# A change to a kernel

A Trainium2 kernel in raw Bass. Each change is traced through the code before it is run; then its result is given, and at the end why.

## The inputs

From the reference program:

~~~python
D_MODEL = 1024
BATCH = 1
SEQ = 512
DEPTH = 4
N_MIXERS = 3
EPS = 1e-6
CHUNK = 128
A_WIDTH = 2 * D_MODEL
A_GROUPS = 8
A_GROUP_DIM = A_WIDTH // A_GROUPS
HEAD_DIM = 128
B_HEADS = D_MODEL // HEAD_DIM
B_PATTERNS = ((128, 1), (512, 4), (2048, 16))
N_B_GROUPS = len(B_PATTERNS)
B_WIDTH = B_HEADS * HEAD_DIM
B_IN_WIDTH = 3 * N_B_GROUPS * B_WIDTH + B_WIDTH
ROPE_DIM = HEAD_DIM // 4
ROPE_THETA = 500000.0
POOL_SIZES = (2, 4, 8, 16)
N_POOL = len(POOL_SIZES)
C_WIDTH = 2 * D_MODEL
C_GROUP = C_WIDTH // N_POOL
N_A = (DEPTH + 2) // 3
N_B = (DEPTH + 1) // 3
N_C = DEPTH // 3
DEPTH_2 = 2
GRID_W = 64
CTX_LEN = 256
N_LAYERS_A = (DEPTH_2 + 2) // N_MIXERS
N_LAYERS_B = (DEPTH_2 + 1) // N_MIXERS
N_LAYERS_C = DEPTH_2 // N_MIXERS
N_MOD = 6
HEAD_DIM_2 = 64
N_HEADS = D_MODEL // (2 * HEAD_DIM_2)
V_HEAD_DIM = 2 * HEAD_DIM_2
Q_BLOCK = 128
ROPE_THETA_2 = 10000.0
D_FF = 4 * D_MODEL
HYENA_EMB_DIM = 33
HYENA_FILTER_ORDER = 64
HYENA_SHORT_WIDTH = 3
CONV_WIDTH = 31
def setup_inputs(seed=0):
    out = dict(first_inputs(seed))
    for name, value in second_inputs(seed + 1).items():
        if name != "x":
            out[name + "_2"] = value
    return out
def setup_inputs(seed=0):
    import zlib
    import numpy as np
    out = dict(_drawn_inputs(seed))
    spreads = {}
    factors = {'b_q_gain': 7.577,
     'b_k_gain': 6.677,
     'norm_mix_pre_2': 3.272,
     'norm_mix_post_2': 4.014,
     'norm_mlp_pre_2': 3.641,
     'norm_mlp_post_2': 4.183,
     'attn_lambda_2': 8.0,
     'attn_subln_2': 7.015,
     'hy_b_in_2': 5.621,
     'hy_b_short_2': 6.767,
     'hy_filt_freq_2': 5.085,
     'hy_b_out_2': 8.0}
    for name, (base, spread) in spreads.items():
        noise = np.random.default_rng([zlib.crc32(name.encode()), seed]).standard_normal(out[name].shape)
        drawn = base * np.exp(spread * noise) if base else spread * noise
        out[name] = jnp.asarray(drawn.astype(out[name].dtype))
    for name, factor in factors.items():
        out[name] = (out[name] * factor).astype(out[name].dtype)
    return out
~~~

## The kernel

This version passes the check below. Parts that the changes do not touch are left out, as marked.

~~~python
from contextlib import ExitStack
import numpy as np
import concourse.bass as bass
from concourse import mybir
F32 = mybir.dt.float32
F32R = mybir.dt.float32r
BF16 = mybir.dt.bfloat16
ALU = mybir.AluOpType
ACT = mybir.ActivationFunctionType
AX = mybir.AxisListType
P = 128
S = 512
D = 1024
KD = D // P
TT = S // P
CTX = 256
CT = CTX // P
AW = 2 * D
DFF = 4 * D
# ... lines 20 to 24 left out
    def __init__(self, ctr, const, levels, back=0):
        self.ctr, self.const, self.levels, self.back = ctr, const, levels, back
class Counter:
    def __init__(self, sem, step, start=0):
        self.sem, self.step, self.const = sem, step, start
class Loop:
    def __init__(self, i, n, per, start, table):
        self.i, self.n, self.per, self.start, self.table = i, n, per, start, table
        self.seen = set()
class Program:
    def __init__(self, nc, sem):
        self.nc, self.sem = nc, sem
        self.eng = {"pe": nc.tensor, "act": nc.scalar, "dve": nc.vector, "pool": nc.gpsimd, "sp": nc.sync}
# ... lines 38 to 43 stand in the diff
        self.names = {}
        self.dry = 0
        self.drytab = None
    def credit(self):
        for n in ("pe", "act", "dve", "pool"):
            self.eng[n].sem_inc(self.ctr[n].sem, CREDIT)
    def dma_counter(self, name):
        self.ctr[name] = Counter(self.sem(name), 16)
        return name
    def emit(self, e, fn, ctr=None, name=None):
        c = self.ctr[ctr or e]
        if not self.dry:
            self.put_waits(e)
            fn(self.eng[e]).then_inc(c.sem, c.step)
        c.const += c.step
        m = Mark(c, c.const, tuple(self.loops))
        if name:
            self.name(name, m)
        return m
    def raw(self, e, fn):
        if not self.dry:
            self.put_waits(e)
            fn(self.eng[e])
    def name(self, name, m):
        self.names[name] = m
        if self.dry and self.drytab is not None:
            self.drytab[name] = (m.ctr, m.const - self.drystart[m.ctr])
        elif self.loops:
            self.loops[-1].seen.add(name)
    def last(self, name):
# ... lines 74 to 93 left out
    def wait(self, e, *marks):
        if self.dry:
            return
        for m in marks:
            if isinstance(m, str):
                m = self.last(m)
            if m is not None:
                self.asked[e].append((m.ctr, self.value(m), (m.levels, m.const - m.back)))
    def put_waits(self, e):
# ... lines 103 to 108 left out
        for (c, _), (_, v) in furthest.items():
# ... lines 110 to 113 left out
            self.eng[e].wait_ge(c.sem, v)
# ... lines 115 to 150 left out
    def A(self, fn, *waits, name=None):
        self.wait("act", *waits)
        return self.emit("act", fn, name=name)
    def pin(self, e):
        if not self.dry:
            self.put_waits(e)
            self.eng[e].sem_inc(self.pins, 1)
    def Adyn(self, fn, *waits, name=None):
        self.wait("act", *waits)
        self.pin("act")
        return self.emit("act", fn, name=name)
    def Vpin(self, fn, *waits, name=None):
        self.wait("dve", *waits)
        self.pin("dve")
        return self.emit("dve", fn, name=name)
    def V(self, fn, *waits, name=None):
        self.wait("dve", *waits)
        return self.emit("dve", fn, name=name)
    def G(self, fn, *waits, name=None):
        self.wait("pool", *waits)
        return self.emit("pool", fn, name=name)
    def T(self, fn, *waits, name=None):
        self.wait("pe", *waits)
        return self.emit("pe", fn, name=name)
# ... lines 175 to 189 left out
def build(nc, I, out):
    ctx = ExitStack()
    with ctx:
        def sem(name):
            return ctx.enter_context(nc.semaphore(name))
        def sb(name, shape, dt=F32, st=ctx):
            return st.enter_context(nc.sbuf_tensor(name, shape, dt))
        pr = Program(nc, sem)
        A, Ad, V, Vp, G, T = pr.A, pr.Adyn, pr.V, pr.Vpin, pr.G, pr.T
# ... lines 199 to 207 left out
        ones, ident = sb("ones", [P, P]), sb("ident", [P, P])
        NCOL = sum(r for pk in PACKS for _, r in pk)
        PK = sb("PK", [P, NCOL])
        mod = sb("mod", [P, 112])
        GC = sb("GC", [P, 2, 5, KD])
        sc2 = sb("sc2", [P, KD, 2])
        eps = sb("eps", [P, 2])
        acc = sb("acc", [P, S])
        rc = sb("rc", [P, 2, TT])
        rs = sb("rs", [P, 2, S])
        sq = sb("sq", [P, 2, S])
        tmp = sb("tmp", [P, 4, S])
        ps = [ctx.enter_context(nc.psum_tensor(f"ps{b}", [P, S], F32)) for b in range(4)]
        psx = ctx.enter_context(nc.psum_tensor("psx", [P, 4, S], F32))
# ... lines 222 to 233 left out
        with ExitStack() as over:
# ... lines 235 to 250 left out
            yt, = phase(("yt", [P, KD, S], F32))
# ... lines 252 to 266 left out
        pr.ctr["hi"] = Counter(sem("hi"), 1, CREDIT)
        pr.ctr["lo"] = Counter(sem("lo"), 1, CREDIT)
        pr.ctr["panels"] = Counter(None, 1, CREDIT)
        nc.scalar.sem_inc(pr.ctr["hi"].sem, CREDIT)
        nc.gpsimd.sem_inc(pr.ctr["lo"].sem, CREDIT)
# ... lines 272 to 283 left out
        def split_panel(s):
            c = pr.ctr[raw[s]]
            pr.wait("act", Mark(c, c.const, tuple(pr.loops), back=-16), "pe_slot%d" % s)
            mh = pr.emit("act", lambda e: e.activation(Wh[:, s, :], Wr[:, s, :], ACT.Copy), ctr="hi")
            pr.wait("pool", mh)
            pr.emit("pool", lambda e: e.tensor_tensor(Wl[:, s, :], Wr[:, s, :], Wh[:, s, :].bitcast(F32), ALU.subtract), ctr="lo")
        def panel(src, tiles, epis, more=True, pre=None, mid=None):
# ... lines 291 to 309 left out
        def tile_F(n, hi, lo, bank, ready=None, kt=KD, cols=S, width=None):
            def go(s):
                pr.wait("pe", "rel%d" % bank)
                m = None
                for k in range(kt):
# ... lines 315 to 320 left out
                    else:
                        m = pr.emit("pe", f)
                return m
            return go
        def tile_T(pair, hi, lo, bank, ready=None):
            def go(s):
                pr.wait("pe", "rel%d" % bank)
                m = None
                for j, t in enumerate(pair):
                    for k in range(KD):
                        if ready:
                            pr.wait("pe", ready(k))
                        f = mm3(ps[bank][:, j * 256:(j + 1) * 256], hi[:, k, t * P:(t + 1) * P], lo[:, k, t * P:(t + 1) * P],
# ... lines 334 to 336 left out
                        else:
                            m = pr.emit("pe", f)
                return m
            return go
        CARRY = [("pe", "rel0", "rel1", "rel2", "rel3"), ("act", "pe_slot0", "pe_slot1")]
        def ksrc(w, k0, n0):
            return w.rearrange("(k p) n -> p k n", p=P)[:, bass.ds(k0, KD), bass.ds(n0, 256)]
        def now(e):
            c = pr.ctr[e]
# ... lines 346 to 361 stand in the diff
                  m, "rc%d" % r)
            return V(lambda e: e.reciprocal(rc[:, r, 0:n], rc[:, r, 0:n]), m)
        def rms_spread(m, o, *waits, r=0, cols=S):
            pr.wait("pe", m, *waits)
            for t in range(cols // P):
                m = T(lambda e: e.matmul(o[:, t * P:(t + 1) * P], rc[:, r, t:t + 1].to_broadcast([P, P]), ident[:],
                                         start=True, stop=True), name="rc%d" % r)
            return m
# ... lines 370 to 373 left out
        for b in range(TT):
            ml = pr.emit("sp", lambda e: e.dma_start(stage[:, b, :], I["x"][0, b * P:(b + 1) * P, :]), ctr="ldx")
        m_x = ml
        m_id = pr.emit("act", lambda e: e.dma_start(ident[:], I["k_ident"]), ctr="ldi")
        for n, pk in enumerate(PACKS):
            r = 0
            for name, cnt in pk:
                ml = pr.emit("act", lambda e: e.dma_start(rows[r:r + cnt, n, :], flat_rows(I[name])), ctr="ldc")
                r += cnt
        m_c = ml
        V(lambda e: e.memset(ones[:], 1.0), name="ones")
        V(lambda e: e.memset(eps[:], EPS))
        V(lambda e: e.memset(acc[:], 0.0), name="acc")
        split_panel(0)
        pr.wait("pe", m_x, m_id, "ones")
        for k in range(KD):
            b = k % 4
            pr.wait("pe", "rel%d" % b)
            for t in range(TT):
                m = T(lambda e: e.transpose(ps[b][:, t * P:(t + 1) * P], stage[:, t, k * P:(k + 1) * P], ident[:]))
# ... lines 394 to 402 stand in the diff
            r = sum(c for _, c in pk)
            m = T(lambda e: e.transpose(psx[:, 0, off:off + r], rows[0:r, n, :], ident[0:r, 0:r]))
            off += r
        m = V(lambda e: e.tensor_copy(PK[:], psx[:, 0, 0:NCOL]), m, name="PK")
        pr.name("relx0", m)
# ... lines 408 to 436 stand in the diff
            while pend:
                fin(*pend.pop(0))
        def y_ready(k):
            return "y%d" % k
        def h_ready(k):
            return "h%d" % k
        def out_product(w, k0, final, hi=Yh, lo=Yl, last_panels=False):
            if final:
                m0 = V(lambda e: e.memset(acc[:], 0.0), "acc_read", name="accw")
            def body(i, last=False):
                def epi(b):
                    def go(m):
                        n = i * 4 + b
                        mx = V(lambda e: e.tensor_tensor(x[:, bass.ds(n, 1), :], x[:, bass.ds(n, 1), :],
                                                         ps[b][:].rearrange("p (a n) -> p a n", a=1), ALU.add),
                               m, name="rel%d" % b)
                        if final:
                            ms = Ad(lambda e: e.activation(sq[:, b % 2, :].rearrange("p (a n) -> p a n", a=1),
                                                           x[:, bass.ds(n, 1), :], ACT.Square), mx, "sqr%d" % (b % 2))
                            V(lambda e: e.tensor_tensor(acc[:], acc[:], sq[:, b % 2, :], ALU.add), ms, "accw", name="accw")
                            pr.name("sqr%d" % (b % 2), pr.names["accw"])
                    return go
                for j in range(2):
                    panel(ksrc(w, k0, i * 512 + j * 256),
                          [tile_F(0, hi, lo, 2 * j, y_ready), tile_F(1, hi, lo, 2 * j + 1, y_ready)],
                          [epi(2 * j), epi(2 * j + 1)])
            pr.loop(2, body, carry=CARRY + [("act", "sqr0", "sqr1"), ("dve", "accw")])
            pr.name("y_free", now("pe"))
            if final:
                pr.name("acc", pr.last("accw"))
        pr.dma_counter("modw0")
        pr.dma_counter("modw1")
        def mod_load(layer, nb, kp):
            src = I["w_mod_2"][layer].rearrange("(k p) n -> p k n", p=P)[:, 2 * kp:2 * kp + 2, bass.ds(nb * 512, 512)]
            pr.wait("act", "modr%d" % (kp % 2))
            pr.emit("act", lambda e: e.dma_start(modw[:, kp % 2, :, :], src), ctr="modw%d" % (kp % 2), name="modl%d" % (kp % 2))
        def mod_use(kp, accs):
            for r in range(2):
                k = 2 * kp + r
                for who, t, nm in accs:
                    w = modw[:, kp % 2, r, :]
                    if k == 0:
                        m = V(lambda e: e.tensor_scalar(t, w, sc2[:, k, who:who + 1], None, ALU.mult), "modl0", "sc2", nm, name=nm)
                    else:
# ... lines 481 to 493 stand in the diff
        def mixer_a(layer, j, summed=None, load_ahead=None):
            win, wout = I["a_w_in"][j], I["a_w_out"][j]
            wsr = vst[:].rearrange("p a n -> p (a n)").rearrange("p (g n) -> p g n", g=8)
            new_phase()
            m_ws = pr.emit("act", lambda e: e.dma_start(wsr, I["a_w_s"][j].rearrange("g i j -> i g j")), ctr="lda")
            m_ws = pr.emit("act", lambda e: e.dma_start(bA[:].rearrange("p g n -> p (g n)"),
                                                        I["a_b_s"][j].rearrange("g i -> (g i)").partition_broadcast(P)), ctr="lda")
            norm(lambda k: pc("norm_gain", layer * KD + k), free="h_free", summed=summed)
            m_cm = G(lambda e: e.affine_select(out=wsr, in_=wsr, compare_op=ALU.is_ge, fill=0.0, base=0,
                                               pattern=[[0, 8], [-1, P]], channel_multiplier=1), m_ws)
            V(lambda e: e.memset(ssA[:, 0:4], 0.0), name="ssA")
            pr.wait("pe", "sc2", "relx1")
            pr.wait("dve", m_ws)
            def v_body(i):
                def epi(q, pair, b):
                    def go(m):
                        for jj, t in enumerate(pair):
                            A(lambda e: e.activation(sq[:, jj, 0:256], ps[b][:, jj * 256:(jj + 1) * 256], ACT.Square,
                                                     accum_out=ssA[:, 4 + 4 * q + t:5 + 4 * q + t]),
                              m, "ssr%d" % q, "sqa%d" % jj, name="sqa%d" % jj)
                        for jj, t in enumerate(pair):
                            mv = V(lambda e: e.tensor_scalar(vA[:, t, bass.ds(i * 512 + q * 256, 256)],
                                                             ps[b][:, jj * 256:(jj + 1) * 256], 1.0, None, ALU.mult), "sqa1")
                        pr.name("rel%d" % b, mv)
                        if b % 2:
                            V(lambda e: e.tensor_tensor(ssA[:, 0:4], ssA[:, 0:4], ssA[:, 4 + 4 * q:8 + 4 * q], ALU.add),
                              "sqa1", "ssA", name="ssA")
                            pr.name("ssr%d" % q, pr.names["ssA"])
                    return go
                accs = [(0, macc[:], "mac0")] + ([(1, szA[:, 0, :], "mac1")] if j == 0 else [])
                for q in range(2):
                    panel(ksrc(win, 0, AW + i * 512 + q * 256),
                          [tile_T((0, 1), Ah, Al, 2 * q, h_ready), tile_T((2, 3), Ah, Al, 2 * q + 1, h_ready)],
# ... lines 527 to 533 stand in the diff
            for g in range(8):
                b = 2 + g // 4
                pr.wait("pe", "relx%d" % b)
                m = T(lambda e: e.transpose(psx[:, b, (g % 4) * P:(g % 4) * P + P], wsr[:, g, :], ident[:]))
                if g % 4 == 3:
                    m = V(lambda e: e.tensor_copy(wsT[:, g - 3:g + 1, :].rearrange("p g n -> p (g n)"), psx[:, b, :]), m,
# ... lines 540 to 542 left out
            m = A(lambda e: e.activation(ssA[:, 12:16], ssA[:, 0:4], ACT.Sqrt, bias=eps[:, 0:1], scale=1.0 / AW), "ssA")
            m_rv = V(lambda e: e.reciprocal(ssA[:, 12:16], ssA[:, 12:16]), m)
            rv = ssA[:, 12:16]
            for half in range(2):
                def body(i):
                    def epi_z(f):
                        def go(m):
                            A(lambda e: e.activation(szA[:, f, :], ps[f][:], ACT.Silu), m, "szr%d" % f, name="rel%d" % f)
# ... lines 551 to 556 left out
                    accs = [(0, macc[:], "mac0")]
                    for f in range(2):
                        vt = V(lambda e: e.tensor_tensor(vst[:, f, :].rearrange("p (t n) -> p t n", t=TT),
                                                         vA[:, :, bass.ds(q * 256 + f * P, P)],
                                                         rv.rearrange("p (t a) -> p t a", a=1).to_broadcast([P, TT, P]), ALU.mult),
                               m_rv, "vst%d" % f, name="vsw%d" % f)
                    panel(ksrc(win, 0, 2 * AW + q * 256), [tile_F(0, Ah, Al, 0), tile_F(1, Ah, Al, 1)], [epi_z(0), epi_z(1)],
                          pre=lambda: (mod_load(j, q + 4, 0), mod_load(j, q + 4, 1)),
                          mid=lambda: (mod_use(0, accs), mod_use(1, accs)))
                    for f in range(2):
                        pr.wait("pe", "vsw%d" % f, "relx%d" % (2 * f))
                        pr.pin("pe")
                        for t in range(TT):
                            fn = lambda e: e.matmul(psx[:, 2 * f, t * P:(t + 1) * P], vst[:, f, t * P:(t + 1) * P],
                                                    wsT[:, bass.ds(q, 1), :].rearrange("p a n -> p (a n)"), start=True, stop=True)
                            if t < TT - 1:
                                pr.raw("pe", fn)
                            else:
                                T(fn, name="vst%d" % f)
                    m_mix = [pr.names["vst0"], pr.names["vst1"]]
# ... lines 577 to 583 stand in the diff
                        bb = bA[:, bass.ds(q, 1), :].to_broadcast([P, TT, P])
                        y = tmp[:, f, :]
                        y3 = y.rearrange("p (t n) -> p t n", t=TT)
                        m = V(lambda e: e.scalar_tensor_tensor(y3, psx[:, 2 * f, :].rearrange("p (t n) -> p t n", t=TT), gcol, bb,
                                                               ALU.mult, ALU.add), m_mix[f], "tmp%d" % f, name="relx%d" % (2 * f))
                        m = V(lambda e: e.tensor_tensor(y, y, szA[:, f, :], ALU.mult), m, "rel%d" % f, name="szr%d" % f)
                        m = V(lambda e: e.tensor_tensor(y, y, ps[2 + f][:], ALU.mult), m, "ut%d" % f, name="rel%d" % (2 + f))
                        mh = Ad(lambda e: e.activation(Yh[:, bass.ds(i * 2 + f, 1), :], y.rearrange("p (a n) -> p a n", a=1), ACT.Copy), m)
                        pend.append((f, mh))
                    for f, mh in pend:
                        y = tmp[:, f, :].rearrange("p (a n) -> p a n", a=1)
                        V(lambda e: e.tensor_tensor(Yl[:, bass.ds(i * 2 + f, 1), :], y, Yh[:, bass.ds(i * 2 + f, 1), :].bitcast(F32),
                                                    ALU.subtract), mh, name="tmp%d" % f)
                pr.wait("act", "y_free")
                pr.wait("dve", "y_free")
                pr.loop(4, body, carry=CARRY + carry_mod + [("act", "szr0", "szr1"), ("dve", "vst0", "vst1", "tmp0", "tmp1"),
                                                            ("pe", "relx0", "relx2")])
                for k in range(KD):
                    pr.name("y%d" % k, now("dve"))
                pr.name("h_free", now("pe"))
                if half and load_ahead:
# ... lines 605 to 613 stand in the diff
            s3 = src.rearrange("p (a n) -> p a n", a=1)
            mh = (Ad if dyn else A)(lambda e: e.activation(hi[:, bass.ds(k, 1), :], s3, ACT.Copy), m)
            m = V(lambda e: e.tensor_tensor(lo[:, bass.ds(k, 1), :], s3, hi[:, bass.ds(k, 1), :].bitcast(F32), ALU.subtract), mh)
            if slot:
                pr.name(slot, m)
            if name:
# ... lines 620 to 622 left out
        def rope(q, cs, m, t=tmp[:, 3, :], name="tmp3", add=V):
            t = t[0:q.shape[0], :]
            m1 = Vp(lambda e: e.stream_shuffle(t, q, swap), m, name)
            m2 = V(lambda e: e.tensor_tensor(t, t, cs[:, 1, :], ALU.mult), m1)
            m3 = V(lambda e: e.tensor_tensor(q, q, cs[:, 0, :], ALU.mult), m1)
            return add(lambda e: e.tensor_tensor(q, q, t, ALU.add), m2, m3, name=name)
        pr.dma_counter("ldb")
        psf = psx[:].rearrange("p b n -> p (b n)")
# ... lines 631 to 635 left out
        def mixer_b():
# ... lines 637 to 648 left out
            scale = 1.0 / float(np.sqrt(P))
            def body(i):
# ... lines 651 to 655 left out
                def epi_qk(dst, gain, b):
                    def go(m):
# ... lines 658 to 661 left out
                        ms = A(lambda e: e.activation(sq[:, r, :], ps[b][:], ACT.Square), m, "sqr%d" % r)
# ... lines 663 to 687 left out
                nb = 0
# ... lines 689 to 702 left out
                def scores(hh, j):
                    W, u, v = NB[j] * P, j % 2, j
                    po = 0 if u == 0 else 1024
                    pr.wait("pe", *qk_done, "relx0", "relx1", "relx2")
# ... lines 707 to 712 left out
                    for n, (pos, g, t, c) in enumerate(runs):
                        fn = lambda e: e.matmul(psf[:, pos * P:(pos + c) * P], QB[:, g, hh, j * P:(j + 1) * P],
# ... lines 715 to 732 left out
                def flip(n):
# ... lines 734 to 736 left out
                    tb, nm = turn[n % 3]
                    pr.wait("pe", done[u][0], nm)
# ... lines 739 to 745 left out
                def values(n):
# ... lines 747 to 760 left out
                    def back():
                        m2 = T(lambda e: e.transpose(ps[1][:, j * P:(j + 1) * P], onB[:, j % 2, :], ident[:]), m, "rel1", name="on%d" % (j % 2))
                        if j == TT - 1:
                            y = rs[:, hh, :]
                            m2 = V(lambda e: e.tensor_tensor(y, ps[1][:], sq[:, hh, :], ALU.mult), m2, "z%d" % hh, "rsr%d" % hh, name="rel1")
# ... lines 766 to 794 left out
        def mixer_c():
# ... lines 796 to 803 left out
            for g in range(4):
                def epi_x(n, b):
                    def go(m):
                        r = n % 2
                        m = A(lambda e: e.activation(xcC[:, r, 16:], ps[b][:], ACT.Copy), m, "xcr%d" % r, name="rel%d" % b)
                        src = xcC[:, r, :]
                        for step in range(g + 1):
# ... lines 811 to 813 left out
                            src = dst
# ... lines 815 to 844 left out
        def product_to_yt(w, k0, bias=None, add=False, squares=False, loops=True, more=True):
            if squares:
                V(lambda e: e.memset(acc[:], 0.0), "acc_read", name="accw")
            def body(i, more=True):
                def epi(b):
                    def go(m):
                        n = i * 4 + b
                        p3 = ps[b][:].rearrange("p (a n) -> p a n", a=1)
                        if add:
                            mx = V(lambda e: e.tensor_tensor(yt[:, bass.ds(n, 1), :], yt[:, bass.ds(n, 1), :], p3, ALU.add), m, "ytw", name="rel%d" % b)
                        elif bias:
                            mx = V(lambda e: e.tensor_scalar(yt[:, bass.ds(n, 1), :], p3, PK[:, bass.ds(col[bias] + n, 1)], None, ALU.add),
                                   m, name="rel%d" % b)
                        else:
                            mx = V(lambda e: e.tensor_scalar(yt[:, bass.ds(n, 1), :], p3, 1.0, None, ALU.mult), m, name="rel%d" % b)
                        if squares:
                            ms = Ad(lambda e: e.activation(sq[:, b % 2, :].rearrange("p (a n) -> p a n", a=1), yt[:, bass.ds(n, 1), :],
                                                           ACT.Square), mx, "sqr%d" % (b % 2))
                            V(lambda e: e.tensor_tensor(acc[:], acc[:], sq[:, b % 2, :], ALU.add), ms, "accw", name="accw")
                            pr.name("sqr%d" % (b % 2), pr.names["accw"])
# ... lines 865 to 868 left out
            car = CARRY + ([("act", "sqr0", "sqr1"), ("dve", "accw")] if squares else [])
            if more:
                pr.loop(2, body, carry=car)
            else:
                body(0)
                body(1, False)
# ... lines 875 to 881 stand in the diff
            ms, mp = None, None
            for k in range(KD):
                t = tmp[:, k % 4, :]
                mt = V(lambda e: e.scalar_tensor_tensor(t, yt[:, k, :], GC[:, l, which, k:k + 1], psx[:, 3, :], ALU.mult, ALU.mult),
# ... lines 886 to 895 stand in the diff
            def mcol(l, c, who=0):
                o = 96 if who else 48 * l
                return mod[:, o + 8 * c:o + 8 * c + 8]
            for l in range(2):
                for w, name, c in ((0, "norm_mix_pre_2", 1), (1, "norm_mix_post_2", 2), (2, "norm_mlp_pre_2", 4), (3, "norm_mlp_post_2", 5)):
                    g = PK[:, col[name] + KD * l:col[name] + KD * l + KD]
                    V(lambda e: e.scalar_tensor_tensor(GC[:, l, w, :], mcol(l, c), 1.0 if w % 2 == 0 else 0.0, g, ALU.add, ALU.mult))
            g = PK[:, col["norm_mix_pre_2"]:col["norm_mix_pre_2"] + KD]
            V(lambda e: e.scalar_tensor_tensor(GC[:, 0, 4, :], mcol(0, 1, 1), 1.0, g, ALU.add, ALU.mult))
# ... lines 905 to 907 left out
        def shift(l, c, who=0):
            o = (96 if who else 48 * l) + 8 * c
            return lambda k: mod[:, o + k:o + k + 1]
        pr.dma_counter("ldd")
        def load_attention():
            for t in range(CT):
                pr.emit("act", lambda e: e.dma_start(QD[:, 2 * t:2 * t + 2, :].rearrange("p a n -> p (a n)"),
                                                     I["ctx_2"][0, t * P:(t + 1) * P, :]), ctr="ldd")
            pr.emit("act", lambda e: e.dma_start(ropeD[:], I["k_ropeD"]), ctr="ldd")
            ml = pr.emit("act", lambda e: e.dma_start(PD[:, 0, 0:256],
                                                      I["attn_lambda_2"][0].rearrange("a n -> (a n)").partition_broadcast(P)), ctr="ldd")
            pr.name("attention_in", ml)
        def attention2():
# ... lines 921 to 935 left out
            def body(i):
# ... lines 937 to 1003 left out
                def values(h, j, ev):
                    c, b = 2 * (j % 2), 2 + h % 2
                    pr.wait("pe", "rel%d" % b)
                    for t in range(6):
                        if t in (0, 4):
                            pr.wait("pe", ev[t // 4])
                        fn = lambda e: e.matmul(ps[b][:, j * P:(j + 1) * P], VD[:, t, h * P:(h + 1) * P],
# ... lines 1011 to 1019 left out
                    ms = A(lambda e: e.activation(acc[:], ps[b][:], ACT.Copy), "acch")
# ... lines 1021 to 1047 left out
                pr.name("qk_free", now("pe"))
            pr.loop(2, body, carry=CARRY + [("act", "qk_free", "y_free", "tmp0", "tmp2", "sqr0", "sqr1", "acch", "p1", "pd0", "pd1"),
                                            ("dve", "qk_free", "y_free", "tmp1", "tmp3"),
                                            ("pe", "relx0", "relx1", "relx2", "relx3")])
            for k in range(KD):
                pr.name("y%d" % k, now("dve"))
            pr.name("h_free", now("pe"))
            pr.name("rsr0", pr.last("p1"))
# ... lines 1056 to 1066 stand in the diff
                        def go(m):
                            m = A(lambda e: e.activation(tmp[:, b, :], ps[b][:], ACT.Relu), m, "tmp%d" % b, name="rel%d" % b)
                            m = V(lambda e: e.tensor_tensor(tmp[:, b, :], tmp[:, b, :], tmp[:, b, :], ALU.mult), m)
                            pr.wait("act", "y_free")
                            pr.wait("dve", "y_free")
                            split_tile(tmp[:, b, :], m, i * 4 + b, dyn=True, slot="tmp%d" % b, name="yb%d" % b)
                        return go
                    for j in range(2):
                        panel(ksrc(win, 0, iq * D + i * 512 + j * 256), [tile_F(0, Ah, Al, 2 * j, h_ready), tile_F(1, Ah, Al, 2 * j + 1, h_ready)],
# ... lines 1076 to 1082 left out
                product_to_yt(wout, iq * KD, add=True, more=more, squares=squares)
            pr.loop(3, quarter, carry=CARRY + [("act", "tmp0", "tmp1", "tmp2", "tmp3", "y_free"), ("dve", "y_free")])
            quarter(3, more=not last, squares=True)
            pr.name("h_free", now("pe"))
            return post(l, 3, last)
# ... lines 1088 to 1096 left out
        def load_filters():
# ... lines 1098 to 1106 left out
            for d, s_ in ld:
                ml = pr.emit("act", lambda e: e.dma_start(d, s_), ctr="ldf")
            pr.name("filters_in", ml)
        def context_tiles(ks):
            cst = QD[:].rearrange("p (t a) n -> p t (a n)", t=CT)
            pr.wait("pe", "attention_in")
            for k in ks:
                b = k % 2
                pr.wait("pe", "rel%d" % b)
                for t in range(CT):
# ... lines 1117 to 1123 stand in the diff
            load_attention()
            merged_gains()
            for e in ("pe", "dve", "act"):
                pr.wait(e, "filters_in")
            m = None
            for j in range(3):
                lhs, rhs = (w1F[:], zF[:]) if j == 0 else (w2F[:, j - 1, :], hdF[:, (j - 1) % 2, :])
                pr.wait("pe", "relx0")
                m = T(lambda e: e.matmul(psx[0:64, 0, :], lhs, rhs, start=True, stop=True), *([m] if m else []))
                a, k = tmp[0:64, 0, :], kF[:]
                m = V(lambda e: e.tensor_scalar(a, psx[0:64, 0, :], colF[0:64, j:j + 1], colF[0:64, 3:4], ALU.add, ALU.mult), m, name="relx0")
                m = V(lambda e: e.tensor_scalar(k, a, 1.0 / TWO_PI, MAGIC, ALU.mult, ALU.add), m)
                m = V(lambda e: e.tensor_scalar(k, k, MAGIC, None, ALU.subtract), m)
                for c in (C1, C2, C3):
                    m = V(lambda e: e.scalar_tensor_tensor(a, k, -c, a, ALU.mult, ALU.add), m)
                m = V(lambda e: e.tensor_scalar(a, a, -PI_IN, PI_IN, ALU.max, ALU.min), m)
                m = A(lambda e: e.activation(hdF[:, j % 2, :], a, ACT.Sin), m, name="tmp0")
# ... lines 1141 to 1148 stand in the diff
                    pr.wait("pe", m, "relx0", "relx1")
                    pr.raw("pe", lambda e: e.matmul(psx[:, 0, :], hd[:, t * P:(t + 1) * P], woF[:, c0:c0 + 512], start=True, stop=True))
                    mp = T(lambda e: e.matmul(psx[:, 1, :], hd[:, t * P:(t + 1) * P], woF[:, D + c0:D + c0 + 512], start=True, stop=True))
                    md = A(lambda e: e.activation(tmp[:, 0, :], dlF[:, c0:c0 + 512], ACT.Exp, scale=colF[:, 4 + t:5 + t]), now("dve"), now("act"))
                    m1 = V(lambda e: e.tensor_tensor(tmp[:, 1, :], psx[:, 0, :], tmp[:, 0, :], ALU.mult), mp, md, now("dve"), "hs_free", name="relx0")
                    if t == 0:
                        m2 = V(lambda e: e.scalar_tensor_tensor(tmp[:, 2, :], psx[:, 1, :], colF[:, 8:9], tmp[:, 0, :], ALU.mult, ALU.mult), name="relx1")
                    else:
                        m2 = V(lambda e: e.tensor_tensor(tmp[:, 2, :], psx[:, 1, :], tmp[:, 0, :], ALU.mult), name="relx1")
                    V(lambda e: e.tensor_tensor(hsF[:, t, :], tmp[:, 1, :], tmp[:, 2, :], ALU.add), m2)
                    mh = V(lambda e: e.tensor_tensor(hdiffF[:, t, :], tmp[:, 1, :], tmp[:, 2, :], ALU.subtract), m2)
                for fi in range(TT):
                    for w, src in ((0, hsF), (1, hdiffF)):
                        pr.wait("pe", mh, "relx%d" % (2 + w))
                        for k in range(TT):
                            fn = lambda e: e.matmul(psx[:, 2 + w, :], tabF[:, w, k, fi * P:(fi + 1) * P], src[:, k, :], start=(k == 0), stop=(k == TT - 1))
                            if k < TT - 1:
                                pr.raw("pe", fn)
                            else:
                                m3 = T(fn)
                        mk = A(lambda e: e.activation(kcF[:, w, :], psx[:, 2 + w, :], ACT.Copy, scale=1.0 / S), m3, "kst%d" % w, name="relx%d" % (2 + w))
                        pr.wait("act", mk)
                        pr.emit("act", lambda e: e.dma_start(kspec[w, fi, :, c0:c0 + 512], kcF[:, w, :]), ctr="stf%d" % w, name="kst%d" % w)
                pr.name("hs_free", now("pe"))
            pr.name("tmp0", now("dve"))
        pr.dma_counter("ldh")
        pr.dma_counter("ldk")
        def hyena(summed):
# ... lines 1177 to 1188 left out
            def body(i):
                for jj in range(2):
                    def epi(part, f, b):
                        def go(m):
# ... lines 1193 to 1202 left out
                            last = t if part else x0H[:, bass.ds(n, 1), :].rearrange("p a n -> p (a n)")
# ... lines 1204 to 1220 left out
            for half, (spectra, m_k) in enumerate(((kS0, m_k0), (kS, m_k1))):
# ... lines 1222 to 1229 left out
                for fi in range(TT):
                    bc, bs = 2 * (fi % 2), 2 * (fi % 2) + 1
                    for w, b in ((0, bc), (1, bs)):
                        pr.wait("pe", "rel%d" % b)
                        for k in range(TT):
                            fn = lambda e: e.matmul(ps[b][:], tabH[:, w, k, fi * P:(fi + 1) * P], wtH[:, k, :], start=(k == 0), stop=(k == TT - 1))
                            if k < TT - 1:
                                pr.raw("pe", fn)
                            else:
                                m = T(fn)
                    yr, yi, kc, ks = yS[:, 0, fi, :], yS[:, 1, fi, :], spectra[:, 0, fi, :], spectra[:, 1, fi, :]
                    a, t = V(lambda e: e.tensor_tensor(yr, ps[bc][:], kc, ALU.mult), m, "ys_free"), None
                    a = V(lambda e: e.tensor_tensor(tmp[:, 0, :], ps[bs][:], ks, ALU.mult), "tmp0")
                    b1 = V(lambda e: e.tensor_tensor(yi, ps[bc][:], ks, ALU.mult), name="rel%d" % bc)
                    b2 = V(lambda e: e.tensor_tensor(tmp[:, 1, :], ps[bs][:], kc, ALU.mult), "tmp1", name="rel%d" % bs)
                    V(lambda e: e.tensor_tensor(yr, yr, tmp[:, 0, :], ALU.subtract), a, name="tmp0")
                    my = V(lambda e: e.tensor_tensor(yi, yi, tmp[:, 1, :], ALU.add), b2, name="tmp1")
                pr.name("wt_free", now("pe"))
                for n in range(4):
# ... lines 1249 to 1251 left out
                    for w in range(2):
                        for fi in range(TT):
                            fn = lambda e: e.matmul(ps[b][:], yS[:, w, fi, n * P:(n + 1) * P], tabH[:, w, fi, :], start=(w + fi == 0), stop=(w == 1 and fi == TT - 1))
                            if w == 0 or fi < TT - 1:
                                pr.raw("pe", fn)
                            else:
                                m = T(fn)
                    t = tmp[:, 2 + n % 2, :]
                    tn = "tmp%d" % (2 + n % 2)
                    m = V(lambda e: e.scalar_tensor_tensor(t, wH[:, g, :], pc("hy_bias_2", g), ps[b][:], ALU.mult, ALU.add), m, tn, name="rel%d" % b)
                    m = V(lambda e: e.tensor_tensor(t, t, x0H[:, g, :], ALU.mult), m)
                    split_tile(t, m, g, slot=tn, name="y%d" % g)
# ... lines 1264 to 1270 stand in the diff
        mixer_a(3, 1, load_ahead=load_filters)
        filters()
        summed = attention2()
        summed = mlp(0, summed)
        summed = hyena(summed)
        mlp(1, summed, last=True)
        new_phase()
        pr.dma_counter("out")
        for t in range(TT):
            for q in range(2):
                b = (2 * t + q) % 4
                pr.wait("pe", "rel%d" % b)
                for k in range(4):
                    m = T(lambda e: e.transpose(ps[b][:, k * P:(k + 1) * P], x[:, 4 * q + k, t * P:(t + 1) * P], ident[:]))
                m = V(lambda e: e.tensor_copy(stage[:, t, q * 512:(q + 1) * 512], ps[b][:]), m, name="rel%d" % b)
            pr.wait("act", m)
            mo = pr.emit("act", lambda e: e.dma_start(out[0, t * P:(t + 1) * P, :], stage[:, t, :]), ctr="out")
# ... lines 1288 to 1349 left out
~~~

## The check

Each version is built for the chip and then run in the instruction-level simulator with its race detector on. The run must end, and the outputs must be finite and agree with the reference within bounds. A version can fail by a data race, a semaphore race, a deadlock, NaN or inf, wrong values, a read of memory that it has not written, or a refusal by the build. The simulator fills memory that was never written with NaN and refuses most reads of bytes that still belong to an earlier tile. The race detector takes semaphore waits and drains, with what follows from them, as order. Queue order serves between TensorE's matmuls and transposes, except in the row-tile case below; on another engine it does not order a compute instruction's write after an earlier compute instruction's read, whatever the distance. It also counts as data races, when nothing orders them, two engines on one PSUM bank and 32-partition quadrant, reads included; two matmuls from different row tiles of one tiling mode into one bank and quadrant; and two Pool instructions in which different Q7 cores both read or both write the same 16 partitions, the cores being counted from each operand's start partition. A wait on an engine's compute instruction covers its earlier compute instructions. Most reads of SBUF or PSUM bytes last written under another tensor's name are refused, padding included.

## Change 1, to the kernel above

~~~diff
--- before.py
+++ after.py
@@ -38,6 +38,8 @@
         self.ctr = {}
         for n in ("pe", "act", "dve", "pool"):
             self.ctr[n] = Counter(sem("done_" + n), 1, CREDIT)
+        for n in ("pe", "act", "dve", "pool"):
+            self.ctr["norm_" + n] = Counter(sem("norm_" + n), 1)
         self.pins = sem("pins")
         self.asked = {e: [] for e in self.eng}
         self.loops = []
@@ -346,16 +348,18 @@
             return Mark(c, c.const, tuple(pr.loops))
         def new_phase(*more):
             for e in ("act", "dve", "pe", "pool") + more:
-                pr.wait(e, now("act"), now("dve"), now("pe"), now("pool"))
-        def rms_sum(src, o, *waits, cols=S, start=True, stop=True, name=None):
+                pr.wait(e, now("act"), now("dve"), now("pe"), now("pool"), now("norm_act"), now("norm_dve"), now("norm_pool"))
+        def rms_sum(src, o, *waits, cols=S, name=None):
             pr.wait("pe", *waits)
             for t in range(cols // P):
-                fn = lambda e: e.matmul(o[:, t:t + 1], src[:, t * P:(t + 1) * P], ones[:, 0:1],
-                                         start=start and t == 0, stop=stop and t == cols // P - 1)
+                fn = lambda e: e.matmul(o[:, t:t + 1], src[:, t * P:(t + 1) * P], ones[:, 0:1], start=True, stop=True)
                 if t < cols // P - 1:
                     pr.raw("pe", fn)
                 else:
                     return T(fn, name=name)
+        def square_sum(k, *waits, cols=S):
+            return T(lambda e: e.matmul(psx[:, 2, 0:cols], ones[:], sq[:, k % 2, 0:cols], start=(k == 0), stop=(k == KD - 1)),
+                     *waits, name="sqr%d" % (k % 2))
         def rms_inverse(m, n_feat, o, r=0, cols=S):
             n = cols // P
             m = A(lambda e: e.activation(rc[:, r, 0:n], o[:, 0:n], ACT.Sqrt, bias=eps[:, 0:1], scale=1.0 / n_feat),
@@ -394,9 +398,9 @@
             mx = V(lambda e: e.tensor_copy(x[:, k, :], ps[b][:]), m, name="rel%d" % b)
             ms = A(lambda e: e.activation(sq[:, k % 2, :], x[:, k, :], ACT.Square), mx, "sqr%d" % (k % 2))
             if k:
-                rms_sum(sq[:, 1 - k % 2, :], psx[:, 2, :], m_sq, start=(k == 1), stop=False, name="sqr%d" % (1 - k % 2))
+                square_sum(k - 1, m_sq)
             m_sq = ms
-        summed0 = rms_sum(sq[:, 1, :], psx[:, 2, :], m_sq, start=False, name="sqr1")
+        summed0 = square_sum(KD - 1, m_sq)
         pr.wait("pe", m_c)
         off = 0
         for n, pk in enumerate(PACKS):
@@ -408,29 +412,36 @@
         m = A(lambda e: e.activation(sc2[:, :, 0], PK[:, col["c_2"]:col["c_2"] + KD], ACT.Silu), "PK")
         m_sc = A(lambda e: e.activation(sc2[:, :, 1], PK[:, col["c_ctx_2"]:col["c_ctx_2"] + KD], ACT.Silu), name="sc2")
         def norm(gain, bias=None, srcx=x, hi=Ah, lo=Al, free="pe_all", cols=S, tag="h", summed=None):
+            def on(e, fn, *waits):
+                pr.wait(e, *waits)
+                return pr.emit(e, fn, ctr="norm_" + e)
             if summed is None:
-                summed = rms_sum(acc, psx[:, 2, :], "acc", "relx2", cols=cols, name="acc_read")
-            m = rms_inverse(summed, D, psx[:, 2, :], cols=cols)
-            pr.name("relx2", m)
-            m = rms_spread(m, psx[:, 3, :], "relx3", cols=cols)
+                m = rms_inverse(rms_sum(acc, psx[:, 2, :], "acc", "relx2", cols=cols, name="acc_read"), D, psx[:, 2, :], cols=cols)
+                pr.name("relx2", m)
+                m = rms_spread(m, psx[:, 3, :], "relx3", cols=cols)
+                r, free_r = psx[:, 3, 0:cols], "relx3"
+            else:
+                r, free_r = rs[:, 0, 0:cols], "rsr0"
+                m = A(lambda e: e.activation(r, psx[:, 2, 0:cols], ACT.Sqrt, bias=eps[:, 0:1], scale=1.0 / D), summed, free_r, name="relx2")
+                m = V(lambda e: e.reciprocal(r, r), m)
             for e in ("act", "dve", "pool"):
                 pr.wait(e, free)
             pend = []
             def fin(k, mh):
                 t, h = tmp[:, k % 4, 0:cols], hi[:, k, :].bitcast(F32)
-                m = (G if k % 2 else V)(lambda e: e.tensor_tensor(lo[:, k, :], t, h, ALU.subtract), mh)
+                m = on("pool" if k % 2 else "dve", lambda e: e.tensor_tensor(lo[:, k, :], t, h, ALU.subtract), mh)
                 pr.name("%s%d" % (tag, k), m)
                 pr.name("tmp%d" % (k % 4), m)
             for k in range(KD):
                 t = tmp[:, k % 4, 0:cols]
-                mt = V(lambda e: e.scalar_tensor_tensor(t, srcx[:, k, :], gain(k), psx[:, 3, 0:cols], ALU.mult, ALU.mult), m, "tmp%d" % (k % 4))
+                mt = on("dve", lambda e: e.scalar_tensor_tensor(t, srcx[:, k, :], gain(k), r, ALU.mult, ALU.mult), m, "tmp%d" % (k % 4))
                 if k == KD - 1:
-                    pr.name("relx3", mt)
+                    pr.name(free_r, mt)
                 if bias:
-                    A(lambda e: e.activation(hi[:, k, :], t, ACT.Identity, bias=bias(k)), mt)
-                    mh = A(lambda e: e.activation(t, t, ACT.Identity, bias=bias(k)))
+                    on("act", lambda e: e.activation(hi[:, k, :], t, ACT.Identity, bias=bias(k)), mt)
+                    mh = on("act", lambda e: e.activation(t, t, ACT.Identity, bias=bias(k)))
                 else:
-                    mh = A(lambda e: e.activation(hi[:, k, :], t, ACT.Copy), mt)
+                    mh = on("act", lambda e: e.activation(hi[:, k, :], t, ACT.Copy), mt)
                 pend.append((k, mh))
                 if len(pend) > 1:
                     fin(*pend.pop(0))
@@ -481,13 +492,15 @@
                         m = V(lambda e: e.scalar_tensor_tensor(t, w, sc2[:, k, who:who + 1], t, ALU.mult, ALU.add),
                               "modl%d" % (kp % 2), nm, name=nm)
             pr.name("modr%d" % (kp % 2), m)
-        def mod_sum(nb, accs):
-            pr.wait("pe", *[nm for _, _, nm in accs])
-            pr.pin("pe")
+        def mod_sum(layer, nb, accs):
             for who, t, nm in accs:
-                for r in range(4):
-                    m = T(lambda e: e.matmul(psx[:, 1, bass.ds(nb * 4 + (64 * who + r), 1)], t[:, r * P:(r + 1) * P], ones[:, 0:1],
-                                             start=True, stop=True))
+                c = 96 if who else 48 * layer
+                m = T(lambda e: e.matmul(psx[:, 1, :], ones[:], t, start=True, stop=True), nm, "relx1")
+                t3 = t.rearrange("p (r n) -> p r n", r=4)
+                m = V(lambda e: e.tensor_tensor(t3, psx[:, 1, :].rearrange("p (r n) -> p r n", r=4),
+                                                ident[:].rearrange("p (a n) -> p a n", a=1).to_broadcast([P, 4, P]), ALU.mult),
+                      m, name="relx1")
+                m = V(lambda e: e.tensor_reduce(mod[:, bass.ds(nb * 4 + c, 4)], t3, AX.X, ALU.add), m)
                 pr.name(nm, m)
             pr.name("modsum", m)
         pr.dma_counter("lda")
@@ -527,7 +540,7 @@
                           [epi(q, (0, 1), 2 * q), epi(q, (2, 3), 2 * q + 1)],
                           pre=lambda: (mod_load(j, i, 2 * q), mod_load(j, i, 2 * q + 1)),
                           mid=lambda: (mod_use(2 * q, accs), mod_use(2 * q + 1, accs)))
-                mod_sum(i, accs)
+                mod_sum(j, i, accs)
             carry_mod = [("act", "modr0", "modr1"), ("dve", "mac0", "mac1")]
             pr.loop(4, v_body, carry=CARRY + carry_mod + [("act", "ssr0", "ssr1", "sqa0", "sqa1"), ("dve", "ssA")])
             pr.wait("pe", m_cm)
@@ -577,7 +590,7 @@
                     panel(ksrc(win, 0, q * 256), [tile_F(0, Ah, Al, 2), tile_F(1, Ah, Al, 3)], [epi_u(0), epi_u(1)],
                           pre=lambda: (mod_load(j, q + 4, 2), mod_load(j, q + 4, 3)),
                           mid=lambda: (mod_use(2, accs), mod_use(3, accs)))
-                    mod_sum(q + 4, accs)
+                    mod_sum(j, q + 4, accs)
                     pend = []
                     for f in range(2):
                         gcol = PK[:, bass.ds(col["a_v_gain"] + j * 16 + q * 2 + f, 1)]
@@ -605,9 +618,9 @@
                     load_ahead()
                 out_product(wout, half * KD, half == 1)
             bc = col["b_mod_2"] + 48 * j
-            V(lambda e: e.tensor_tensor(mod[:, 48 * j:48 * j + 48], psx[:, 1, 0:48], PK[:, bc:bc + 48], ALU.add), "modsum", name="relx1")
+            V(lambda e: e.tensor_tensor(mod[:, 48 * j:48 * j + 48], mod[:, 48 * j:48 * j + 48], PK[:, bc:bc + 48], ALU.add), "modsum")
             if j == 0:
-                V(lambda e: e.tensor_tensor(mod[:, 96:112], psx[:, 1, 64:80], PK[:, bc:bc + 16], ALU.add), name="relx1")
+                V(lambda e: e.tensor_tensor(mod[:, 96:112], mod[:, 96:112], PK[:, bc:bc + 16], ALU.add))
         def split_tile(src, m, k, hi=None, lo=None, dyn=False, slot=None, name=None):
             hi = Yh if hi is None else hi
             lo = Yl if lo is None else lo
@@ -875,7 +888,7 @@
             if squares:
                 pr.name("acc", pr.last("accw"))
             pr.name("y_free", now("pe"))
-        def post(l, which, last=False):
+        def post(l, which, last=False, zero=False):
             m = rms_inverse(rms_sum(acc, psx[:, 3, :], "acc", "relx3", name="acc_read"), D, psx[:, 3, :])
             m = rms_spread(m, psx[:, 3, :])
             pr.wait("pool", now("act"))
@@ -886,10 +899,12 @@
                        m, "tmp%d" % (k % 4))
                 mx = (G if k % 2 else V)(lambda e: e.tensor_tensor(x[:, k, :], x[:, k, :], t, ALU.add), mt, name="tmp%d" % (k % 4))
                 pr.name("xw%d" % k, mx)
+                if zero:
+                    pr.name("ytw", G(lambda e: e.memset(yt[:, k, :], 0.0), mt))
                 if last:
                     continue
                 ms = A(lambda e: e.activation(sq[:, k % 2, :], x[:, k, :], ACT.Square), mx, "sqr%d" % (k % 2))
-                mp = rms_sum(sq[:, k % 2, :], psx[:, 2, :], ms, "relx2", start=(k == 0), stop=(k == KD - 1), name="sqr%d" % (k % 2))
+                mp = square_sum(k, ms, "relx2")
             pr.name("relx3", mt)
             return mp
         def merged_gains():
@@ -1056,11 +1071,10 @@
             pr.name("rsr1", pr.last("p1"))
             new_phase()
             product_to_yt(wout, 0, squares=True)
-            return post(0, 1)
+            return post(0, 1, zero=True)
         def mlp(l, summed, last=False):
             norm(lambda k: GC[:, l, 2, k:k + 1], shift(l, 3), free="h_free", summed=summed)
             win, wout = I["w_mlp_in_2"][l], I["w_mlp_out_2"][l]
-            V(lambda e: e.memset(yt[:], 0.0), name="ytw")
             def quarter(iq, more=True, squares=False):
                 def inner(i):
                     def epi(b):
@@ -1117,7 +1131,7 @@
                     m = T(lambda e: e.transpose(ps[b][:, t * P:(t + 1) * P], cst[:, t, k * P:(k + 1) * P], ident[:]))
                 m = V(lambda e: e.tensor_copy(xctx[:, k, :], ps[b][:, 0:CTX]), m, name="rel%d" % b)
                 ms = A(lambda e: e.activation(sq[:, b, 0:CTX], xctx[:, k, :], ACT.Square), m, "sqr%d" % b)
-                m = rms_sum(sq[:, b, :], psx[:, 2, :], ms, "relx2", cols=CTX, start=(k == 0), stop=(k == KD - 1), name="sqr%d" % b)
+                m = square_sum(k, ms, "relx2", cols=CTX)
             return m
         def filters():
             new_phase()
@@ -1141,8 +1155,8 @@
                 summed = context_tiles(range(3 * j, min(3 * j + 3, KD)))
             hd = hdF[:, 0, :]
             norm(lambda k: GC[:, 0, 4, k:k + 1], shift(0, 0, 1), xctx, Uh, Ul, free="relx3", cols=CTX, tag="u", summed=summed)
-            pr.wait("act", now("pool"))
-            pr.wait("dve", now("pool"), now("act"))
+            for e in ("act", "dve"):
+                pr.wait(e, now("norm_act"), now("norm_dve"), now("norm_pool"))
             for half in range(2):
                 c0 = half * 512
                 for t in range(TT):
@@ -1264,7 +1278,7 @@
                 pr.name("ys_free", now("pe"))
             new_phase()
             product_to_yt(wout, 0, bias="hy_b_out_2", squares=True)
-            return post(1, 1)
+            return post(1, 1, zero=True)
         mixer_a(0, 0, summed0)
         mixer_b()
         mixer_c()
~~~

### Trace

1. Hunks in order.
- `Program.__init__`: adds semaphores `norm_pe/act/dve/pool`, step 1, start 0.
- `new_phase`: also waits on three norm counters. `rms_sum` loses its accumulation arguments. New `square_sum`: all-ones matmul of `sq[:, k % 2]` into psx bank 2, width `cols`.
- Prologue: `square_sum(k - 1)` and a closing one.
- `norm`: the summed path puts the root in `rs[:, 0]` instead of bank 3, and loop work goes through `on()` to norm counters.
- `mod_sum`: 512-wide matmul into bank 1, multiply by `ident`, `tensor_reduce` into `mod`. Two callers and the final adds follow.
- `post`: `zero` clears `yt` on Pool; `mlp` drops its DVE memset.
- `context_tiles`, `filters`, attention and hyena returns follow.

2. Norm counters. `norm` is called from straight code in `mixer_a`, `mlp` and `filters`, so the increments happen outside loops. Each semaphore is raised by one engine only: per call, 8 DVE multiplies plus 4 subtracts on `norm_dve`, 4 on `norm_pool`, 8 or 16 on `norm_act`. Starting at 0 without credit matters only for a previous-trip value inside a loop, and no trip emits on these counters. `norm_pe` stays unused. A mark such as `h3` read inside `v_body` carries empty levels and a constant.

3. Does some `now("dve")` or `now("pool")` lose cover? `new_phase` names the three used norm counters. In `filters`, `now("pool")` and `now("act")` became waits of act and dve on all three. Then `md` writes `tmp[:, 0]` on ACT after norm_dve and norm_pool are complete, so readers of tmp0 are done; tmp1 and tmp2 writes by DVE likewise. In `post`, `pr.wait("pool", now("act"))` protects `x` and `yt`; the norm's ACT work reads only tmp. The norm's DVE reads of x precede `mt` on the same engine, and waiting on `mt` covers earlier DVE instructions. Uses in the omitted parts of mixer_b, mixer_c, attention and hyena cannot be checked here.

4. `square_sum` values. lhsT is ones [128,128], rhs is sq [128,512]; every output row holds the column sum over partitions. k=0 starts, k=1..6 add, k=7 stops. In the prologue, k=1 issues sum 0, k=7 issues sum 6, then 7 closes. Bank 2 receives no other group between: transposes use ps0..3 and psx bank 0. In `context_tiles`, b = k % 2 matches the `sq` slot and the width is 256; the filter layers use bank 0. PE waits `relx2`, the last reader. `rms_sum` with start on every column clears bits, not data; the Trainium skill's PSUM page says the bytes remain, and nothing accumulates there now.

5. `norm`, summed path. ACT reads bank 2 after `summed`, writes `rs[:, 0]`, and the reciprocal waits on it. The multiply waits on the reciprocal. Reuse: `rsr0` becomes the k=7 multiply, covering the seven before it. For mlp(0) `rsr0` is p1's mark, and a phase barrier also lies before it. x odd tiles written by Pool reach the multiply through square → PE sum → Sqrt → reciprocal. Result 1/sqrt(sum/D + eps) is identical on all partitions, as the spread gave. With bias, ACT reads t into hi and then rewrites t with no wait between. That pair is a read followed by a write on one queue, which queue order does not settle; both lines stood adjacent and unwaited before, in the version that passed, and only their semaphore differs. The printed lines do not show what orders them; the change adds no new pair.

6. `mod_sum` values. PSUM[p, r*128+n] is the full sum of column r*128+n. Times ident[p,n], reduced over n, gives the sum for column r*128+p, which was the old content of psx[p, nb*4+r]. nb runs 0..3, then 4..11: columns 0..47 plus 48*layer. For `who`=1, nb 0..3 gives 96..111, inside width 112. Final adds cover exactly these. The multiply has one PSUM input and one SBUF input. `ident` came by DMA; PE waited on `m_id`, and DVE waits on PE. All is fp32 in shapes [P,4,128] to [P,4].

7. Order around bank 1. Matmul waits `nm` and `relx1`; multiply waits the matmul, and overwrites t after PE has read it; reduce waits the multiply; `nm` becomes the reduce, so the next k=0 write of `macc` is held. For the second accumulator, `relx1` is the first one's multiply. `relx1` is missing from the second loop's carry. Could trip 0 overwrite bank 1 while the last `v_body` multiply reads it? The matmul also waits `nm`, a `mod_use` result of the same trip, later on DVE than that multiply. Covered. Before `v_body`, `pr.wait("pe", "sc2", "relx1")` stands.

8. `szA[:, 0, :]` is a sharper place. In layer 0 its last user in `v_body` is now the DVE reduce, formerly PE. The first Silu in the next loop writes it on ACT, waiting on PE product m and `szr0`. The in-loop `szr0` value for trip 0 falls several DVE counts before the loop start, perhaps short of the reduce. The `ssA` wait is earlier too. But the carry has `("pe", "relx0", "relx2")`, and bank 2 is released by the wsT tensor_copy on DVE, issued after `mod_sum`. PE waits on that copy before the panel, and ACT on the panel. The copy's name lies in the omitted lines; the carry and the `relx%d` wait are what point to it.

9. Final `mod` adds: the first waits `modsum`, the last reduce. The second, on 96..111, reads reduces older still, and follows that wait on the same engine.

10. `yt` clearing. G memset k waits `mt`, the DVE read of yt[k]. ACT's squares of yt are covered by Pool's wait on act. All cores write their own partitions from start 0. `ytw` ends as the k=7 mark, and a wait on it covers k=0..6. `product_to_yt(add=True)` waits `ytw` on DVE before its first add, inside two loops, with a constant value since the mark is from outside. The product that fills yt and its squares precede `post`, so nothing writes it between. Both mlp calls follow a `zero=True` post. mlp's own post does not clear, and hyena writes yt plainly.

11. Build rules: bank 1 and bank 2 outputs are at most 512 fp32, one bank each. `tensor_reduce(out, in, AX.X, ALU.add)` is positional; its signature is not shown. The added semaphores number four.

12. Weighing. No printed line yields a fault. The riskiest new access is the DVE rewrite and reduce of `szA[:, 0, :]` against the following Silu, closed by the PE carry on `relx2`. Remaining doubt is in omitted users of `now(...)` after a norm. The forecast is that it passes.

Verdict before the run: it passes the check (chance of passing: 77 in 100).

### Result

The version passed the check.

## Why change 1 passed

A near version failed with a data race:

~~~text
RaceCondition: Single-core race (core 0)
WRITE(tmp) without proper synchronization with prior op READ(tmp) which is Pool instruction #211, but this WRITE is only synchronized with Pool instructions through #210.
Prior Instruction I-10737 :  PL TensorTensor wait:S[norm_act]>=44 out=[dt.float32r@Ul_set+1280:[[2048, 128], [1, 256]]] in=[dt.float32@tmp_set+512:[[2048, 128], [1, 256]], dt.float32@Uh_set+1280:[[2048, 128], [1, 256]]] op=AluOpType.subtract  update:S[norm_pool]++1
[cut]
~~~

From that version to this one (the hunks that bear on the fault; 4 others are left out):

~~~diff
--- before.py
+++ after.py
@@ -1157,6 +1156,6 @@
             hd = hdF[:, 0, :]
             norm(lambda k: GC[:, 0, 4, k:k + 1], shift(0, 0, 1), xctx, Uh, Ul, free="relx3", cols=CTX, tag="u", summed=summed)
-            pr.wait("act", now("pool"))
-            pr.wait("dve", now("pool"), now("act"))
+            for e in ("act", "dve"):
+                pr.wait(e, now("norm_act"), now("norm_dve"), now("norm_pool"))
             for half in range(2):
                 c0 = half * 512
~~~

The change is safest to doubt where `norm` leaves the counters that other code waits on. Its multiplies, activations and subtracts now raise `norm_dve`, `norm_act` and `norm_pool`, so `now("pool")`, which reads `done_pool`, no longer covers them. After the context norm, `filters` reuses `tmp`. The loop waiting on `now("norm_act"), now("norm_dve"), now("norm_pool")` for ACT and DVE keeps that right.

The near version kept `now("pool")` and `now("act")` there. Its message names the Pool subtract with output `Ul_set+1280` and input `tmp_set+512`. 1280/256 gives k=5, and 512/512 gives slot 1. The wait `norm_act>=44` fits 32 earlier increments plus 2 × 6.

The last earlier cover on DVE is the k=7 multiply, which waits `tmp3`, the k=3 Pool subtract. That fits #210, with k=5 as #211. The unordered write is likely the DVE one into `tmp[:, 1, :]`; the message prints only the reader.

The rule that a write must be ordered after another engine's read, by semaphore waits and drains with what follows from them, comes from the check's text and the message. The kernel before the change had these lines too, but the subtract then went through `G` on `done_pool`, so `now("pool")` covered it.

The four other hunks between the two versions are left out here; the message points at this one.

On a chip. No chip run of this version is shown, and a pass in the simulator leaves that open.

The trace in hindsight. The forecast was right. Step 3 decided it: it tied the waits in `filters` to the three norm counters and to tmp0 and tmp1, which is where the near version raced. Step 12 ranked `szA` as riskiest instead.

False in step 3: "the norm's ACT work reads only tmp". With a bias it also reads `mod`, and the Sqrt reads psx bank 2. Too broad in step 4, if read for every sum: "PE waits `relx2`". It holds for `post` and `context_tiles`, while the prologue's calls pass only `m_sq`. Step 2's list of callers is incomplete: the 32 `norm_act` increments before the context norm are four calls of eight, and `mixer_a` makes only two, so left-out code calls `norm` as well.

Step 8 rested on left-out lines, the name of the `wsT` copy and the loop's treatment of carries. The result settles that the check accepts the `szA` reuse, step 5's pair on `t`, the hidden `now(...)` uses and the `tensor_reduce` call. What orders step 5's pair stays unshown.

To carry over. When instructions move to a new semaphore counter, find each wait on the old counter that covered them, above all where their scratch buffer is reused next, and check that it names the new counter, or a compute instruction of the same engine issued after the moved ones.
